# A change to a kernel

A Trainium2 kernel in raw Bass. Each change is traced through the code before it is run; then its result is given, and at the end why.

## The inputs

From the reference program:

~~~python
D_MODEL = 1024
BATCH = 1
SEQ = 512
DEPTH = 2
DEC_BATCH = 1
DEC_SEQ = 1024
PAST_LEN = 128
GRID_W = 64
BLOCK = 128
HEAD_DIM = 64
CONV_DIM = D_MODEL // 2
CONV_WIDTH = 31
WIN_HEADS = (D_MODEL // 2) // HEAD_DIM
WIN_KV_HEADS = 2
WINDOW = 128
ROT_DIM_B = HEAD_DIM // 4
ROPE_THETA_B = 500000.0
AX_HEADS = D_MODEL // HEAD_DIM
AX_KV_HEADS = 4
ROPE_THETA_C = 10000.0
N_EXPERTS = 16
D_EXPERT = D_MODEL
CAPACITY_FACTOR = 2
ALPHA = (2 * DEPTH) ** 0.25
BETA = (8 * DEPTH) ** -0.25
N_EVEN = (DEPTH + 1) // 2
N_ODD = DEPTH // 2
AB_Q = WIN_HEADS * HEAD_DIM
AB_KV = WIN_KV_HEADS * HEAD_DIM
AB_IN = 2 * CONV_DIM + AB_Q + 2 * AB_KV
C_Q = AX_HEADS * HEAD_DIM
C_KV = AX_KV_HEADS * HEAD_DIM
C_IN = C_Q + 2 * C_KV
LN_EPS = 1e-5
RMS_EPS = 1e-6
kernel_name = 'hybrid_conv_window_axial_ec_encoder'
_drawn_inputs = setup_inputs
def setup_inputs(seed: int = 0) -> dict:
    key = jax.random.key(seed)
    ks = jax.random.split(key, 24)
    nrm = jax.random.normal
    f32 = jnp.float32
    d = D_MODEL
    return {
        'x_prompt': nrm(ks[0], (BATCH, SEQ, d), f32),
        'x_sample': nrm(ks[1], (DEC_BATCH, DEC_SEQ, d), f32),
        'ab_w_in': nrm(ks[2], (N_EVEN, d, AB_IN), f32) * d ** -0.5,
        'ab_conv_w': nrm(ks[3], (N_EVEN, CONV_WIDTH, CONV_DIM), f32) * CONV_WIDTH ** -0.5,
        'ab_conv_b': nrm(ks[4], (N_EVEN, CONV_DIM), f32) * 0.02,
        'ab_conv_ln_g': 1.0 + 0.02 * nrm(ks[5], (N_EVEN, CONV_DIM), f32),
        'ab_conv_ln_b': 0.02 * nrm(ks[6], (N_EVEN, CONV_DIM), f32),
        'ab_sink': nrm(ks[7], (N_EVEN, WIN_HEADS), f32),
        'ab_w_out': nrm(ks[8], (N_EVEN, CONV_DIM + AB_Q, d), f32) * (CONV_DIM + AB_Q) ** -0.5 * BETA,
        'c_w_in': nrm(ks[9], (N_ODD, d, C_IN), f32) * d ** -0.5,
        'c_q_norm': 1.0 + 0.02 * nrm(ks[10], (N_ODD, HEAD_DIM), f32),
        'c_k_norm': 1.0 + 0.02 * nrm(ks[11], (N_ODD, HEAD_DIM), f32),
        'c_w_out': nrm(ks[12], (N_ODD, C_Q, d), f32) * C_Q ** -0.5 * BETA,
        'ln1_g': 1.0 + 0.02 * nrm(ks[13], (DEPTH, d), f32),
        'ln1_b': 0.02 * nrm(ks[14], (DEPTH, d), f32),
        'moe_router': nrm(ks[15], (DEPTH, d, N_EXPERTS), f32) * d ** -0.5,
        'moe_w_gate': nrm(ks[16], (DEPTH, N_EXPERTS, d, D_EXPERT), f32) * d ** -0.5,
        'moe_w_up': nrm(ks[17], (DEPTH, N_EXPERTS, d, D_EXPERT), f32) * d ** -0.5,
        'moe_w_down': nrm(ks[18], (DEPTH, N_EXPERTS, D_EXPERT, d), f32) * D_EXPERT ** -0.5 * BETA,
        'ln2_g': 1.0 + 0.02 * nrm(ks[19], (DEPTH, d), f32),
        'ln2_b': 0.02 * nrm(ks[20], (DEPTH, d), f32),
    }
def setup_inputs(seed=0):
    import zlib
    import numpy as np
    out = dict(_drawn_inputs(seed))
    spreads = {}
    factors = {'ab_conv_b': 8.0,
     'ab_conv_ln_g': 8.0,
     'ab_conv_ln_b': 8.0,
     'ab_sink': 45.566,
     'c_q_norm': 8.0,
     'c_k_norm': 8.0}
    for name, (base, spread) in spreads.items():
        noise = np.random.default_rng([zlib.crc32(name.encode()), seed]).standard_normal(out[name].shape)
        drawn = base * np.exp(spread * noise) if base else spread * noise
        out[name] = __import__('jax').numpy.asarray(drawn.astype(out[name].dtype))
    for name, factor in factors.items():
        out[name] = (out[name] * factor).astype(out[name].dtype)
    return out
~~~

## The kernel

This version passes the check below. Parts that the changes do not touch are left out, as marked.

~~~python
from contextlib import ExitStack, contextmanager
import numpy as np
import concourse.bass as bass
from concourse import mybir
P = 128
D = 1024
KD = D // P
SEQ = (512, 1024)
GROUP_TILES = tuple(s // P for s in SEQ)
GROUP_FIRST = (0, GROUP_TILES[0])
TILES = sum(GROUP_TILES)
TOK = TILES * P
HALF = 512
DEPTH = 2
DH = 64
# ... lines 16 to 18 left out
WIN_H, WIN_KV = 8, 2
WIN_Q, WIN_KVD = WIN_H * DH, WIN_KV * DH
AB_IN = 2 * CONV + WIN_Q + 2 * WIN_KVD
ROT = DH // 4
AX_H, AX_KV = 16, 4
# ... lines 24 to 26 left out
EXPERTS = 16
CAP = tuple(2 * s // EXPERTS for s in SEQ)
SLOTS = sum(CAP)
# ... lines 30 to 34 left out
PROMPT_ROW = 32
# ... lines 36 to 43 left out
        self.eng, self.sem, self.base, self.here = eng, sem, 0, 0
# ... lines 45 to 61 left out
class Tile:
    def __init__(self, i, n):
        self.t, self.pair, self.slot = i * 2 + n, i + n // 2, n % 2
        self.i, self.n = i, n
    def next(self, by=1):
        return Tile(self.i, self.n + by)
# ... lines 68 to 77 left out
class Core:
# ... lines 79 to 90 left out
    def sb(self, name, shape, dt=F32):
# ... lines 92 to 96 left out
    def sem(self, name):
        self.count += 1
        self.sems.append(self.nc.alloc_semaphore(f"{name}_{self.count}"))
        return self.sems[-1]
    def block(self):
        return self.nc.Block()
def row_broadcast(vector, parts=P):
    return vector.rearrange("(o n) -> o n", o=1).to_broadcast([parts, vector.shape[0]])
# ... lines 105 to 118 left out
def project_conv_window(c, m, glu, keys, values):
    nc = c.nc
    QK = WIN_Q + WIN_KVD
    QK2 = QK + WIN_KVD
    with c.stage():
        w = c.sb("w_in", [P, KD, AB_IN])
        ident = c.sb("ident", [P, P])
        x = c.sb("x", [P, 2, D])
        rope = c.sb("rope", [P, 2, 2 * ROT])
        xT = c.sb("xT", [P, 2, D])
# ... lines 129 to 134 left out
        ident_in, qkv_in, w_in, x_in = c.sem("ident_in"), c.sem("qkv_in"), c.sem("w_in"), [c.sem("x_in0"), c.sem("x_in1")]
# ... lines 136 to 139 left out
        with c.block() as block:
            @block.sync
            def _(sp):
                def load(a):
                    sp.dma_start(x[:, a.slot, :], m["x"][bass.ds(a.t * P, P), :]).then_inc(x_in[a.slot], 16)
                    sp.dma_start(rope[:, a.slot, :], m["rope_b"][bass.ds(a.t * P, P), :]).then_inc(x_in[a.slot], 16)
# ... lines 146 to 230 left out
            def _(v):
                s = Steps(v, dve)
                nc.vector.memset(keys[:], 0.0).then_inc(zero, 1)
                nc.vector.memset(values[:], 0.0).then_inc(zero, 1)
# ... lines 235 to 237 left out
                heads = QK // DH
                with s.loop(TILES // 2, 2 * 7) as i:
                    for u in range(2):
# ... lines 241 to 257 left out
                        nc.vector.tensor_copy(qk[:, u, QK + DH:QK2], qk[:, u, WIN_Q:WIN_Q + DH]).then_inc(qk_ready, 1)
# ... lines 259 to 261 left out
def window_and_taps(c, m, keys, values, glu, conv, cat):
    nc = c.nc
    G = WIN_H // WIN_KV
# ... lines 265 to 272 left out
    with c.stage():
        ident = c.sb("ident", [P, P])
# ... lines 275 to 286 left out
        loaded, q_in = c.sem("loaded"), [c.sem(f"q_in{u}") for u in range(TURN)]
        scores, masked, bias, expd, pT_done, pT_act, pT_dve, o_done, o_ready, oT_done, oT_out, dve, tapped, scaled, summed = (
            c.sem(n) for n in ("scores", "masked", "bias", "expd", "pT_done", "pT_act", "pT_dve", "o_done", "o_ready",
                               "oT_done", "oT_out", "dve", "tapped", "scaled", "summed"))
        CUT = 2 * HALF
        with c.block() as block:
            @block.sync
            def _(sp):
                sp.dma_start(ident[:], m["ident"]).then_inc(loaded, 16)
                sp.dma_start(sink[:, 0, :], row_broadcast(m["ab_sink"][0])).then_inc(loaded, 16)
# ... lines 297 to 331 left out
            def _(pe):
                pe.wait_ge(loaded, 64)
                def turn(i, at_last):
                    def qk(n):
# ... lines 336 to 339 left out
                        for h in range(G):
                            head = kv * G + h
                            last = nc.tensor.matmul(s_ps[:, h * HALF:h * HALF + NK], q[:, u % TURN, (head // 2) * P:(head // 2 + 1) * P],
                                                    keys[:, place[kv, head % 2], bass.ds((i * TURN + u) * P, NK)], start=True, stop=True)
                        last.then_inc(scores, 1)
                    def pv(n):
# ... lines 346 to 359 left out
                        for h in range(G):
                            head = kv * G + h
# ... lines 362 to 384 left out
            def _(v):
# ... lines 386 to 390 left out
                def turn(i, at_last):
# ... lines 392 to 407 left out
                    def soft(n):
                        u, kv, b = unit(n)
                        v.wait_ge(scores, i * UNITS + n + 1)
# ... lines 411 to 422 left out
                        nc.vector.tensor_tensor(mx[:, b, 3, :], snk, mx[:, b, 1, :], ALU.subtract).then_inc(bias, 1)
# ... lines 424 to 448 left out
            def _(act):
# ... lines 450 to 454 left out
                def turn(i, at_last):
# ... lines 456 to 473 left out
                    def after(n):
                        u, kv, b = unit(n)
                        act.wait_ge(pT_done, i * UNITS + n + 3)
                        nc.scalar.activation(pT[:, b, 0:CUT], t_ps[:, 0:CUT], ACT.Copy).then_inc(pT_act, 1)
                    def out(u):
                        act.wait_ge(oT_done, i * TURN + u + 1 + TURN)
                        nc.scalar.activation(cat[:, CT:2 * CT, bass.ds((i * TURN + u) * P, P)],
                                             t_ps[:, 0:WIN_Q].rearrange("p (c n) -> p c n", c=CT), ACT.Copy).then_inc(oT_out, 1)
# ... lines 482 to 492 left out
def norm_channels(c, m, acc, cat):
    nc = c.nc
    with c.stage():
# ... lines 496 to 501 left out
        loaded, dve, const = c.sem("loaded"), c.sem("dve"), c.sem("const")
        mean_done, centred, squared, var_done, rooted, normed, cat_done = (
            c.sem(n) for n in ("mean_done", "centred", "squared", "var_done", "rooted", "normed", "cat_done"))
        chunks = TOK // HALF
        with c.block() as block:
# ... lines 507 to 515 left out
            def _(v):
                s = Steps(v, dve)
                v.wait_ge(loaded, 32)
                for n in range(chunks):
                    part = acc[:, :, n * HALF:(n + 1) * HALF]
                    v.wait_ge(mean_done, n + 1)
                    for ct in range(CT):
                        nc.vector.tensor_tensor(part[:, ct, :], part[:, ct, :], mean_ps[:, n * HALF:(n + 1) * HALF], ALU.subtract).then_inc(centred, 1)
# ... lines 524 to 551 left out
            def _(act):
# ... lines 553 to 558 left out
                        act.wait_ge(var_done, n - 1)
                    nc.scalar.activation(sq[:, n % 2], part, ACT.Square).then_inc(squared, 1)
                    act.wait_ge(var_done, n + 1)
                    nc.scalar.activation(rstd[:, n, :], var_ps[:], ACT.Sqrt, bias=eps[:]).then_inc(rooted, 1)
                for n in range(chunks):
                    part = acc[:, :, n * HALF:(n + 1) * HALF]
                    act.wait_ge(normed, CT * (n + 1))
# ... lines 566 to 575 stand in the diff
        ident = c.sb("ident", [P, P])
        gain, shift = c.sb("gain", [P, D]), c.sb("shift", [P, D])
        ah, al = (spare[:, (KD + 2 * n) * D:(KD + 2 * n + 2) * D].rearrange("p (u k n) -> p u k n", u=2, k=KD) for n in range(2))
        x = c.sb("x", [P, 2, D])
        row = c.sb("row", [P, D])
        stats, mv = c.sb("stats", [P, 12]), c.sb("mv", [P, 4])
# ... lines 582 to 591 stand in the diff
                               "neg_ready", "exp_done", "prob_ready", "rT_done", "aff_ready", "dve", "const"))
        x1_out = [c.sem("x1_out0"), c.sem("x1_out1")]
        with c.block() as block:
            @block.sync
# ... lines 596 to 614 stand in the diff
                        sp.wait_ge(res_done, at.t + 1)
                        load(at)
            @block.gpsimd
            def _(pool):
                pool.memset(half[:], -0.5).then_inc(const, 1)
                pool.wait_ge(const, 1)
                with pool.Fori(0, TILES // 2) as i:
# ... lines 622 to 626 left out
            def _(pe):
                def products(at, h, arriving):
# ... lines 629 to 632 left out
                    for k in range(KD):
                        if arriving:
                            pe.wait_ge(w_low, k + 1)
                        for n, (one, other) in enumerate(((ah, wh), (ah, wl), (al, wh))):
# ... lines 637 to 640 left out
                def step(at, product, following, normed, routed):
# ... lines 642 to 653 left out
                    if normed:
                        pe.wait_ge(tables_in, 64)
                        pe.wait_ge(x1_ready, before.t + 1)
                        for k in range(KD):
                            last = nc.tensor.transpose(t_ps[:, k * P:(k + 1) * P], x1[:, before.slot, k * P:(k + 1) * P], ident[:])
                        last.then_inc(xT_done, 1)
                    if routed:
                        pe.wait_ge(prob_ready, old.t + 2)
                        pe.wait_ge(aff_ready, old.t + 1)
                        nc.tensor.transpose(rT_ps[0:EXPERTS, 0:P], prob[:], ident[:]).then_inc(rT_done, 1)
                tile_steps(pe.Fori(0, TILES // 2 - 2), step)
            @block.vector
            def _(v):
                s = Steps(v, dve)
                def low(a):
                    v.wait_ge(a_high, a.t + 1)
                    nc.vector.tensor_tensor(al[:, a.slot, :, :], cat[:, :, bass.ds(a.t * P, P)], ah[:, a.slot, :, :].bitcast(F32), ALU.subtract).then_inc(a_low, 1)
                def step(at, product, following, normed, routed):
                    new, old = at.next(-1), at.next(-2)
                    if normed:
                        v.wait_ge(y_done, new.t + 3)
                        v.wait_ge(a_in[new.slot], new.pair * 16 + 16)
                        nc.vector.scalar_tensor_tensor(row[:], x[:, new.slot, :], ALPHA, y_ps[new.slot][:], ALU.mult, ALU.add).then_inc(res_done, 1)
# ... lines 677 to 680 left out
                        layer_norm_rows(nc, s, row[:], x1[:, new.slot, :], stats, mv, gain[:], shift[:], var_ready, rstd_ready, new.t).then_inc(x1_ready, 1)
                    if following:
                        low(at.next())
                    if routed:
                        v.wait_ge(r_done, old.t + 1)
                        nc.vector.tensor_reduce(pr[:, 0:1], r_ps[:, 0:EXPERTS], AX.X, ALU.max, negate=True).then_inc(neg_ready, 1)
                        v.wait_ge(exp_done, old.t + 1)
                        s.link(nc.vector.reciprocal(pr[:, 2:3], pr[:, 1:2]))
                        nc.vector.tensor_scalar(prob[:], prob[:], pr[:, 2:3], None, ALU.mult).then_inc(prob_ready, 1)
                v.sem_inc(res_done, 2)
# ... lines 691 to 697 stand in the diff
                tile_steps(s.loop(TILES // 2 - 2, 2 * (5 + 1)), step)
            @block.scalar
            def _(act):
                def high(a):
                    act.wait_ge(y_done, a.t + 1)
                    nc.scalar.activation(ah[:, a.slot, :, :], cat[:, :, bass.ds(a.t * P, P)], ACT.Copy).then_inc(a_high, 1)
                def step(at, product, following, normed, routed):
# ... lines 705 to 707 left out
                    if normed:
                        act.wait_ge(x1_ready, new.t + 1)
                        act.wait_ge(x1_out[new.slot], new.pair * 32 + 32)
                        nc.scalar.activation(ax1[:, new.slot, :], x1[:, new.slot, :], ACT.Copy, scale=ALPHA).then_inc(ax_ready, 1)
                        act.dma_start(m["x1"][bass.ds(new.t * P, P), :], x1[:, new.slot, :]).then_inc(x1_out[new.slot], 16)
                        act.wait_ge(ax_ready, new.t + 3)
                        act.dma_start(m["acc"][bass.ds(new.t * P, P), :], ax1[:, new.slot, :]).then_inc(x1_out[new.slot], 16)
# ... lines 715 to 718 left out
                    if normed:
                        act.wait_ge(xT_done, new.t + 3)
                        nc.scalar.activation(xT[:], t_ps[:], ACT.Copy).then_inc(xT_ready, 1)
                    if routed:
                        act.wait_ge(rT_done, old.t + 2)
                        nc.scalar.activation(affinity[:, bass.ds(old.t * P, P)], rT_ps[0:EXPERTS, 0:P], ACT.Copy).then_inc(aff_ready, 1)
                act.sem_inc(xT_done, 2)
                act.sem_inc(y_done, 2)
                act.sem_inc(ax_ready, 2)
                act.sem_inc(aff_ready, 1)
                act.sem_inc(rT_done, 1)
# ... lines 730 to 737 stand in the diff
                for u in range(2):
                    act.wait_ge(x1_out[u], 32 * (TILES // 2) + 32)
def experts(c, m, layer, affinity):
    nc = c.nc
    R = PROMPT_ROW + EXPERTS
    N = SEQ[1]
# ... lines 744 to 746 left out
    RAW, SPLIT = 4, 4
# ... lines 748 to 751 left out
    with c.stage():
        ident = c.sb("ident", [P, P])
        gates, rows = c.sb("gates", [P, 2 * PROMPT_ROW]), c.sb("rows", [P, 2 * PROMPT_ROW], U32)
# ... lines 755 to 758 left out
        raw = c.sb("raw", [P, RAW, 4 * D])
# ... lines 760 to 763 left out
        xT = c.sb("xT", [P, 2, KD, 2, SLOTS], F32R)
# ... lines 765 to 770 left out
        loaded, zeroed, chosen, listed, padded = (c.sem(n) for n in ("loaded", "zeroed", "chosen", "listed", "padded"))
        w_in = [c.sem(f"w_in{n}") for n in range(RAW)]
        x_in = [c.sem("x_in0"), c.sem("x_in1")]
        gids_ready, sids_ready, high_ready, low_ready, piece_done, turned, xh_ready, xT_ready = (
            c.sem(n) for n in ("gids_ready", "sids_ready", "high_ready", "low_ready", "piece_done", "turned", "xh_ready", "xT_ready"))
        cross_ready = c.sem("cross_ready")
        summed, silu_ready, h_made, hi_ready, h_ready, yl_ready, ys_ready, yp_ready, added, dve = (
            c.sem(n) for n in ("summed", "silu_ready", "h_made", "hi_ready", "h_ready", "yl_ready", "ys_ready", "yp_ready", "added", "dve"))
        turn_done = c.sem("turn_done")
# ... lines 780 to 800 left out
        with c.block() as block:
            @block.sync
            def _(sp):
                sp.dma_start(ident[:], m["ident"]).then_inc(loaded, 16)
                gate_up = [m[n].rearrange("l e (k p) f -> (l e) p k f", p=P) for n in ("moe_w_gate", "moe_w_up")]
                down = m["moe_w_down"].rearrange("l e (h k p) d -> (l e) p h k d", p=P, k=2)
                with sp.Fori(0, PAIRS) as i:
                    for u in range(2):
                        which = bass.ds(i * 2 + (u + layer * EXPERTS), 1)
                        for chunk in range(CHUNKS):
                            n = u * CHUNKS + chunk
                            sp.wait_ge(low_ready, i * (2 * PIECES) + 2 * n + 2)
                            for part in range(2):
# ... lines 814 to 819 left out
                                sp.dma_start(to, src).then_inc(w_in[n % RAW], 16)
# ... lines 821 to 859 left out
            def _(pe):
# ... lines 861 to 873 left out
                nc.tensor.transpose(y_ps[:, 64:64 + R], wheref[:], ident[0:R, 0:R]).then_inc(listed, 1)
# ... lines 875 to 878 left out
                def pair(i, at_last):
                    for u in range(2):
                        e = i * 2 + u
                        pe.wait_ge(xT_ready, e * QUADS + QUADS)
                        for f in range(GU):
                            pe.wait_ge(low_ready, e * PIECES + f + 1 + 2 * RAW)
                            pe.wait_ge(summed, e * KD + f + 1)
                            wh, wl = split_view(high, f), split_view(low, f)
# ... lines 887 to 902 left out
                        for n in range(GU, PIECES):
                            pe.wait_ge(low_ready, e * PIECES + n + 1 + 2 * RAW)
                            wh, wl = split_view(high, n), split_view(low, n)
# ... lines 906 to 935 left out
            def _(act):
                def split(e, n):
                    chunk = n // 2
                    if n % 2 == 0:
                        i, u = e
                        at = u * CHUNKS + chunk
                        act.wait_ge(w_in[at % RAW], i * (2 * CHUNKS // RAW * 32) + (at // RAW * 32 + 32))
                    act.wait_ge(piece_done, (e[0] * 2 + e[1]) * PIECES + n + 1)
                    at = e[1] * PIECES + n
                    nc.scalar.activation(split_view(high, at), piece_view(at), ACT.Copy).then_inc(high_ready, 1)
                def turn(u, first, q):
                    act.wait_ge(turned, first + q + 1)
                    nc.scalar.activation(xT[:, u, 2 * q:2 * q + 2, 0, :], turned_view(q), ACT.Copy).then_inc(xh_ready, 1)
# ... lines 949 to 953 left out
                def pair(i, at_last):
                    for u in range(2):
                        e = i * 2 + u
                        for n in range(PIECES):
                            if n < GU:
                                act.wait_ge(piece_done, e * PIECES + n + 1 + SPLIT)
                                act.wait_ge(summed, e * KD + n + 2)
                                nc.scalar.activation(cross[:], sides(n)[:, :, SLOTS:2 * SLOTS], ACT.Copy).then_inc(cross_ready, 1)
                            if 0 < n <= GU:
                                act.wait_ge(h_made, e * KD + n)
                                nc.scalar.activation(hT[:, n - 1, 0:SLOTS], h[:, (n - 1) % 2, :], ACT.Copy).then_inc(hi_ready, 1)
# ... lines 965 to 974 left out
                        nc.scalar.activation(yl[:], yp_ps[PC:2 * PC, :], ACT.Copy, scale=gsel[PC:2 * PC, u, 1:2]).then_inc(yl_ready, 1)
                        act.wait_ge(turn_done, e + 2)
                        nc.scalar.activation(ys, y_ps[:], ACT.Copy, scale=gsel[:, u, 0:1]).then_inc(ys_ready, 1)
                pairs_of(act, pair)
            @block.vector
            def _(v):
# ... lines 981 to 987 left out
                def split(e, u, n):
                    v.wait_ge(high_ready, e * PIECES + n + 1)
                    at = u * PIECES + n
                    nc.vector.tensor_tensor(split_view(low, at), piece_view(at), split_view(high, at).bitcast(F32), ALU.subtract).then_inc(low_ready, 1)
                def turn(u, first, q):
                    v.wait_ge(xh_ready, first + q + 1)
                    nc.vector.tensor_tensor(xT[:, u, 2 * q:2 * q + 2, 1, :], turned_view(q),
                                            xT[:, u, 2 * q:2 * q + 2, 0, :].bitcast(F32), ALU.subtract).then_inc(xT_ready, 1)
                def rest_of_h(e, n):
# ... lines 997 to 999 left out
                    nc.vector.tensor_tensor(hT[:, n, SLOTS + PC:2 * SLOTS], hf[:, 0:SC], hT[:, n, 0:SC].bitcast(F32), ALU.subtract).then_inc(h_ready, 1)
# ... lines 1001 to 1018 left out
                nc.vector.tensor_scalar(wheref[0:EXPERTS, :], wheref[0:EXPERTS, :], float(SEQ[0]), None, ALU.add).then_inc(chosen, 1)
# ... lines 1020 to 1053 left out
def project_axial(c, m, keys, values):
    nc = c.nc
    QK = AX_Q + AX_KVD
# ... lines 1057 to 1059 left out
    with c.stage():
        w = c.sb("w_in", [P, KD, C_IN])
        ident = c.sb("ident", [P, P])
        gain, shift = c.sb("gain", [P, D]), c.sb("shift", [P, D])
# ... lines 1064 to 1066 left out
        x2 = c.sb("x2", [P, 2, D])
# ... lines 1068 to 1070 left out
        xT = c.sb("xT", [P, D])
# ... lines 1072 to 1076 left out
        tables_in, rope_in, w_in, r_in, x2_out, q_out = c.sem("tables_in"), c.sem("rope_in"), [c.sem(f"w_in{k}") for k in range(KD)], [c.sem("r_in0"), c.sem("r_in1")], [c.sem("x2_out0"), c.sem("x2_out1")], [c.sem("q_out0"), c.sem("q_out1")]
        const, dve, var_ready, rstd_ready, x2_ready, xT_done, xT_ready, qkv_done, copied, squared, ms_ready, rms_ready = (
            c.sem(n) for n in ("const", "dve", "var_ready", "rstd_ready", "x2_ready", "xT_done", "xT_ready", "qkv_done", "copied",
                               "squared", "ms_ready", "rms_ready"))
        rotated, high_ready, parts_ready, qkT_done, qT_ready = (
            c.sem(n) for n in ("rotated", "high_ready", "parts_ready", "qkT_done", "qT_ready"))
# ... lines 1083 to 1086 left out
        with c.block() as block:
            @block.sync
            def _(sp):
                sp.dma_start(gain[:], row_broadcast(m["ln2_g"][0])).then_inc(tables_in, 16)
                sp.dma_start(shift[:], row_broadcast(m["ln2_b"][0])).then_inc(tables_in, 16)
                sp.dma_start(norm2[:, 0, :], row_broadcast(m["c_q_norm"][0])).then_inc(tables_in, 16)
                sp.dma_start(norm2[:, 1, :], row_broadcast(m["c_k_norm"][0])).then_inc(tables_in, 16)
                sp.dma_start(ident[:], m["ident"]).then_inc(tables_in, 16)
                def load(a):
                    sp.dma_start(r[:, a.slot, :], m["acc"][bass.ds(a.t * P, P), :]).then_inc(r_in[a.slot], 16)
# ... lines 1097 to 1099 left out
                for k in range(KD):
                    sp.dma_start(w[:, k, :], m["c_w_in"][0][k * P:(k + 1) * P, :]).then_inc(w_in[k], 16)
# ... lines 1102 to 1124 left out
            def _(pe):
# ... lines 1126 to 1138 left out
                def step(a, products, following, rotary, old):
                    if old:
                        turn_qk(a.next(-2), 0)
                    for n in range(C_IN // HALF):
                        if products:
# ... lines 1144 to 1146 left out
                            for k in range(KD):
                                if not rotary:
                                    pe.wait_ge(w_in[k], 16)
# ... lines 1150 to 1157 left out
                pe.wait_ge(tables_in, 80)
# ... lines 1159 to 1161 left out
            def _(act):
                def copy_x(a):
                    act.wait_ge(x2_ready, a.t + 3)
                    act.dma_start(m["x2"][bass.ds(a.t * P, P), :], x2[:, a.slot, :]).then_inc(x2_out[a.slot], 16)
                    act.wait_ge(xT_done, a.t + 3)
                    nc.scalar.activation(xT[:], xT_ps[:], ACT.Copy).then_inc(xT_ready, 1)
                def copy_qkv(a):
# ... lines 1169 to 1171 left out
                    nc.scalar.activation(qk[:], qkv_ps[:, 0:QK], ACT.Copy).then_inc(copied, 1)
# ... lines 1173 to 1175 left out
                def high(a):
                    act.wait_ge(rotated, a.t + 1)
                    act.wait_ge(qkT_done, a.t * 2 + 1)
                    heads = qk[:].rearrange("p (h d) -> p h d", d=DH)
                    nc.scalar.activation(q_parts[:, :, 0, :], heads[:, 0:AX_H, :], ACT.Copy)
                    nc.scalar.activation(k_parts[:, :, 0, :], heads[:, AX_H:HEADS, :], ACT.Copy)
                    nc.scalar.activation(k_parts[:, :, 1, :], heads[:, AX_H:HEADS, :], ACT.Copy).then_inc(high_ready, 1)
# ... lines 1183 to 1218 left out
            def _(v):
                s = Steps(v, dve)
                heads = qk[:].rearrange("p (h d) -> p h d", d=DH)
                def norm(a):
# ... lines 1223 to 1225 left out
                    layer_norm_rows(nc, s, r[:, a.slot, :], x2[:, a.slot, :], stats, mv, gain[:], shift[:], var_ready, rstd_ready, a.t).then_inc(x2_ready, 1)
                def rotate(a):
# ... lines 1228 to 1230 left out
                    nc.vector.tensor_scalar(ms[:, 0, :], ms[:, 0, :], 1.0 / DH, RMS_EPS, ALU.mult, ALU.add).then_inc(ms_ready, 1)
                    v.wait_ge(rms_ready, a.t + 1)
                    s.link(nc.vector.tensor_tensor(heads, heads, ms[:, 1, :].rearrange("p (h o) -> p h o", o=1).to_broadcast([P, HEADS, DH]), ALU.mult))
                    for n, lo, hi in ((0, 0, AX_H), (1, AX_H, HEADS)):
                        s.add(nc.vector.tensor_tensor(heads[:, lo:hi, :], heads[:, lo:hi, :], norm2[:, n:n + 1, :].to_broadcast([P, hi - lo, DH]), ALU.mult))
                    s.settle()
                    cos = rope[:, bass.ds(a.t, 1), 0:DH].to_broadcast([P, HEADS, DH])
                    s.add(nc.vector.tensor_tensor(ra[:], heads, cos, ALU.mult))
                    for axis in range(2):
                        lo = axis * DH // 2
                        mid, hi = lo + DH // 4, lo + DH // 2
                        for b, e, x, y in ((lo, mid, mid, hi), (mid, hi, lo, mid)):
                            sin = rope[:, bass.ds(a.t, 1), DH + b:DH + e].to_broadcast([P, HEADS, e - b])
                            s.add(nc.vector.tensor_tensor(rb[:, :, b:e], heads[:, :, x:y], sin, ALU.mult))
                    s.settle()
                    nc.vector.tensor_tensor(heads, ra[:], rb[:], ALU.add).then_inc(rotated, 1)
                    v.wait_ge(high_ready, a.t + 1)
                    nc.vector.tensor_tensor(q_parts[:, :, 1, :], heads[:, 0:AX_H, :], q_parts[:, :, 0, :].bitcast(F32), ALU.subtract)
                    for n in range(2):
                        last = nc.vector.tensor_tensor(k_parts[:, :, 2 + n, :], heads[:, AX_H:HEADS, :], k_parts[:, :, 0, :].bitcast(F32), ALU.subtract)
# ... lines 1251 to 1253 left out
                        norm(a.next())
                    if rotary:
                        rotate(a.next(-1))
                v.wait_ge(tables_in, 80)
                v.sem_inc(x2_ready, 2)
                v.sem_inc(xT_done, 2)
# ... lines 1260 to 1266 stand in the diff
    AHEAD = 2
    NB = 4
    with c.stage():
        ident = c.sb("ident", [P, P])
        q = c.sb("q", [P, 2, SET * P], F32R)
        p = c.sb("p", [P, NB, SEQ[1]])
        pT = c.sb("pT", [P, 2, SEQ[1] // P, SET, P])
# ... lines 1274 to 1279 stand in the diff
            first, tiles = GROUP_FIRST[g], GROUP_TILES[g]
            run(first, 0, 0, False)
            run(first, 1, 1, False)
            with eng.Fori(0, tiles - 2) as i:
                run(i + (first + 1), 0, 2, False)
                run(i + (first + 1), 1, 2, False)
            run(first + tiles - 1, 0, 2, False)
            run(first + tiles - 1, 1, 2, True)
        def set_before(tile, side):
            return (tile, 0) if side == 1 else (tile - 1, 1)
        def number(tile, side, n=0):
            return tile * AX_H + (side * SET + n)
        with c.block() as block:
# ... lines 1293 to 1302 stand in the diff
                pe.sem_inc(pT_done, NB)
                pe.sem_inc(pv_done, 2)
                pe.wait_ge(loaded, 16)
                for g in range(len(SEQ)):
                    nk, first = SEQ[g], GROUP_FIRST[g]
                    def qk(tile, side, n):
                        if n >= SET:
                            tile, side, n = (tile, 1, n - SET) if side == 0 else (tile + 1, 0, n - SET)
                        if n == 0:
                            pe.wait_ge(q_in[side], tile * 16 + 16)
                        pe.wait_ge(expd, number(tile, side, n + 1))
                        for b in range(nk // HALF):
                            at = first * P + b * HALF
                            for part in range(2):
                                last = nc.tensor.matmul(s_ps[n % 2][:, b * HALF:(b + 1) * HALF], q[:, side, n * P:(n + 1) * P],
                                                        keys[:, 2 * (2 * side + n // SHARE) + part, at:at + HALF], start=(part == 0), stop=(part == 1))
                        last.then_inc(scores, 1)
                    def turn(tile, side, n):
                        pe.wait_ge(p_ready, number(tile, side, n + 1))
                        pe.wait_ge(pT_ready, number(tile, side, n + 1))
                        for k in range(nk // P):
                            last = nc.tensor.transpose(t_ps[:, k * P:(k + 1) * P], p[:, n % NB, k * P:(k + 1) * P], ident[:])
                        last.then_inc(pT_done, 1)
                    def pv(tile, side, k):
                        if k == 0:
                            pe.wait_ge(o_out, tile * 2 + side + 1)
                        for kv in range(2):
                            last = nc.tensor.matmul(o_ps[side][DH * kv:DH * (kv + 1), :], values[:, first + k, (2 * side + kv) * DH:(2 * side + kv + 1) * DH],
# ... lines 1331 to 1344 left out
                    pe.wait_ge(pT_ready, number(first + GROUP_TILES[g], 0, 1))
# ... lines 1346 to 1348 left out
            def _(v):
                v.sem_inc(pT_ready, 1)
                for g in range(len(SEQ)):
                    nk, first = SEQ[g], GROUP_FIRST[g]
                    def top(tile, side, n):
                        v.wait_ge(scores, number(tile, side, n + 1 + 2 * SET))
                        nc.vector.tensor_reduce(col[:, n % NB, 0:1], s_ps[n % 2][:, 0:nk], AX.X, ALU.max, negate=True).then_inc(top_ready, 1)
                    def invert(tile, side, n):
                        v.wait_ge(expd, number(tile, side, n + 3))
                        nc.vector.reciprocal(col[:, n % NB, 2:3], col[:, n % NB, 1:2]).then_inc(inverse, 1)
                    def copy(tile, side, n):
                        v.wait_ge(pT_done, number(tile, side, n + 1 + NB))
# ... lines 1361 to 1376 left out
            def _(act):
                act.sem_inc(expd, 2)
                act.sem_inc(o_out, 2)
                for g in range(len(SEQ)):
                    nk, first = SEQ[g], GROUP_FIRST[g]
                    def exps(tile, side, n):
                        act.wait_ge(top_ready, number(tile, side, n + 1))
                        act.wait_ge(pT_done, number(tile, side, n + 1))
                        nc.scalar.activation(p[:, n % NB, 0:nk], s_ps[n % 2][:, 0:nk], ACT.Exp, bias=col[:, n % NB, 0:1],
                                             accum_out=col[:, n % NB, 1:2]).then_inc(expd, 1)
                    def norm(tile, side, n):
                        act.wait_ge(inverse, number(tile, side, n + 1))
                        nc.scalar.activation(p[:, n % NB, 0:nk], p[:, n % NB, 0:nk], ACT.Copy, scale=col[:, n % NB, 2:3]).then_inc(p_ready, 1)
                    def out(tile, side):
                        act.wait_ge(pv_done, tile * 2 + side + 3)
                        nc.scalar.activation(cat[:, SHARE * side:SHARE * (side + 1), bass.ds(tile * P, P)],
                                             o_ps[side][:].rearrange("p (j n) -> p j n", j=SHARE), ACT.Copy).then_inc(o_out, 1)
# ... lines 1394 to 1402 left out
def final_norm(c, m):
    nc = c.nc
    RING = 4
    with c.stage():
        gain, shift = c.sb("gain", [P, D]), c.sb("shift", [P, D])
        r, y = c.sb("r", [P, RING, D]), c.sb("y", [P, RING, D])
        stats, mv, half = c.sb("stats", [P, 12]), c.sb("mv", [P, 4]), c.sb("minus_half", [P, 1])
        loaded, r_in, y_out = c.sem("loaded"), [c.sem(f"r_in{u}") for u in range(RING)], [c.sem(f"y_out{u}") for u in range(RING)]
        dve, var_ready, rstd_ready, gained, y_ready, const = (c.sem(n) for n in ("dve", "var_ready", "rstd_ready", "gained", "y_ready", "const"))
        turns = TILES // RING
        with c.block() as block:
            @block.sync
            def _(sp):
                sp.dma_start(gain[:], row_broadcast(m["ln2_g"][1])).then_inc(loaded, 16)
                sp.dma_start(shift[:], row_broadcast(m["ln2_b"][1])).then_inc(loaded, 16)
# ... lines 1418 to 1423 left out
            def _(pool):
# ... lines 1425 to 1429 left out
                def add(t, u):
                    pool.wait_ge(gained, t + 1 + RING)
                    pool.tensor_tensor(y[:, u, :], y[:, u, :], shift[:], ALU.add).then_inc(y_ready, 1)
# ... lines 1433 to 1442 left out
            def _(v):
                s = Steps(v, dve)
                v.wait_ge(loaded, 32)
                with s.loop(turns, RING * 4) as i:
                    for u in range(RING):
# ... lines 1448 to 1450 left out
                        layer_norm_rows(nc, s, r[:, u, :], y[:, u, :], stats, mv, gain[:], None, var_ready, rstd_ready, t).then_inc(gained, 1)
            @block.scalar
            def _(act):
                for u in range(RING):
                    act.sem_inc(y_out[u], 16)
                with act.Fori(0, turns) as i:
# ... lines 1457 to 1461 left out
def trunk(nc, m):
    m = dict(m)
    for name in ("x1", "x2", "acc", "qT"):
        m[name] = nc.dram_tensor(f"rows_{name}", (TOK, D), F32).ap()
    m["qT_parts"] = nc.dram_tensor("rows_qT_parts", (TOK, 2 * AX_Q), F32).ap()
    c = Core(nc)
    with c.stage():
        affinity = c.sb("affinity", [EXPERTS, TOK])
        with c.stage():
            cat = c.sb("cat", [P, KD, TOK])
            with c.stage():
                keys, values = c.sb("keys", [P, 2 * WIN_KV, TOK + 2 * P]), c.sb("values", [P, TILES + 2, WIN_KVD])
                glu = c.sb("glu", [P, CT, TOK])
                project_conv_window(c, m, glu, keys, values)
                conv = c.sb("conv", [P, CT, TOK])
# ... lines 1477 to 1490 stand in the diff
    f32 = np.float32
    a = {n: np.ascontiguousarray(inputs[n]) for n in
         ("ab_w_in", "ab_sink", "ab_w_out", "c_w_in", "c_q_norm", "c_k_norm", "c_w_out", "ln1_g", "ln1_b",
          "moe_router", "moe_w_gate", "moe_w_up", "moe_w_down", "ln2_g", "ln2_b")}
    a["x"] = np.concatenate([np.asarray(inputs["x_prompt"]).reshape(-1, D), np.asarray(inputs["x_sample"]).reshape(-1, D)])
    a["conv_w"] = np.ascontiguousarray(np.asarray(inputs["ab_conv_w"])[0].reshape(TAPS, CT, P).transpose(2, 1, 0))
    for n, name in (("conv_b", "ab_conv_b"), ("conv_g", "ab_conv_ln_g"), ("conv_beta", "ab_conv_ln_b")):
        a[n] = np.ascontiguousarray(np.asarray(inputs[name])[0].reshape(CT, P).T)
    a["ident"] = np.eye(P, dtype=f32)
    pos = np.concatenate([np.arange(n) for n in SEQ])
# ... lines 1501 to 1508 left out
    a["rope_c"] = table(angles(pos // GRID_W, DH // 2, 10000.0), angles(pos % GRID_W, DH // 2, 10000.0))
    mask = np.zeros((TILES, P, 3 * P), f32)
    for g, n in enumerate(SEQ):
# ... lines 1512 to 1515 left out
    a["mask"] = mask.reshape(TILES * P, 3 * P)
# ... lines 1517 to 1527 left out
~~~

## The check

Each version is built for the chip and then run in the instruction-level simulator with its race detector on. The run must end, and the outputs must be finite and agree with the reference within bounds. A version can fail by a data race, a semaphore race, a deadlock, NaN or inf, wrong values, a read of memory that it has not written, or a refusal by the build. The simulator fills memory that was never written with NaN and refuses most reads of bytes that still belong to an earlier tile.

## Change 1, to the kernel above

~~~diff
--- before.py
+++ after.py
@@ -566,10 +566,17 @@
                     for ct in range(CT):
                         nc.scalar.activation(cat[:, ct, n * HALF:(n + 1) * HALF], part[:, ct, :], ACT.Silu,
                                              bias=par[:, 1, ct:ct + 1], scale=par[:, 0, ct:ct + 1]).then_inc(cat_done, 1)
-def project_out(c, m, layer, w_out, x_src, cat, affinity, spare):
+def out_weight_rows(m, layer, k):
+    w_out = m["ab_w_out"][0] if layer == 0 else m["c_w_out"][0]
+    heads = [2 * k + side if layer == 0 else k // 4 * 8 + side * 4 + k % 4 for side in range(2)]
+    return [w_out[head * DH:(head + 1) * DH, :] for head in heads]
+def early_weight(keys, k):
+    return keys[:, 2 * k:2 * k + 2, 0:SEQ[0]]
+def project_out(c, m, layer, early, x_src, cat, affinity, spare):
     nc = c.nc
     with c.stage():
         raw = c.sb("w_raw", [P, 2, D])
+        EARLY = len(early)
         wh = c.sb("w_high", [P, KD, D], F32R)
         wl = spare[:, 0:KD * D].rearrange("p (k n) -> p k n", k=KD)
         wr = c.sb("router", [P, KD, EXPERTS])
@@ -582,10 +589,15 @@
         half = c.sb("minus_half", [P, 1])
         x1, ax1 = c.sb("x1", [P, 2, D]), c.sb("ax1", [P, 2, D])
         xT = c.sb("xT", [P, D])
+        late = [raw[:, 0, :], raw[:, 1, :], x1[:, 0, :], x1[:, 1, :], ax1[:, 0, :], ax1[:, 1, :], row[:], xT[:]]
+        def raw_weight(k):
+            return early[k] if k < EARLY else late[k - EARLY]
+        def as_raw(k, view):
+            return view if k >= EARLY else view.rearrange("p (j n) -> p j n", n=early[k].shape[2])
         prob, pr = c.sb("prob", [P, EXPERTS]), c.sb("prob_stats", [P, 4])
         y_ps, t_ps = [c.ps("y_ps0", D), c.ps("y_ps1", D)], c.ps("t_ps", D)
         r_ps, rT_ps = c.ps("r_ps", HALF), c.ps("rT_ps", HALF)
-        tables_in, w_in, a_in = c.sem("tables_in"), [c.sem("w_in0"), c.sem("w_in1")], [c.sem("a_in0"), c.sem("a_in1")]
+        tables_in, w_in, a_in = c.sem("tables_in"), [c.sem(f"w_in{k}") for k in range(KD)], [c.sem("a_in0"), c.sem("a_in1")]
         w_high, w_low, a_high, a_low = c.sem("w_high"), c.sem("w_low"), c.sem("a_high"), c.sem("a_low")
         y_done, res_done, var_ready, rstd_ready, x1_ready, ax_ready, xT_done, xT_ready, r_done, neg_ready, exp_done, prob_ready, rT_done, aff_ready, dve, const = (
             c.sem(n) for n in ("y_done", "res_done", "var_ready", "rstd_ready", "x1_ready", "ax_ready", "xT_done", "xT_ready", "r_done",
@@ -596,19 +608,15 @@
             def _(sp):
                 def load(a):
                     sp.dma_start(x[:, a.slot, :], x_src[bass.ds(a.t * P, P), :]).then_inc(a_in[a.slot], 16)
-                for k in range(KD):
-                    if k >= 2:
-                        sp.wait_ge(w_low, k - 1)
-                    for side in range(2):
-                        head = 2 * k + side if layer == 0 else k // 4 * 8 + side * 4 + k % 4
-                        sp.dma_start(raw[DH * side:DH * (side + 1), k % 2, :], w_out[head * DH:(head + 1) * DH, :]).then_inc(w_in[k % 2], 16)
-                    if k == 1:
-                        sp.dma_start(wr[:], m["moe_router"][layer].rearrange("(k p) n -> p k n", p=P)).then_inc(tables_in, 16)
-                        sp.dma_start(ident[:], m["ident"]).then_inc(tables_in, 16)
-                        sp.dma_start(gain[:], row_broadcast(m["ln1_g"][layer])).then_inc(tables_in, 16)
-                        sp.dma_start(shift[:], row_broadcast(m["ln1_b"][layer])).then_inc(tables_in, 16)
-                        load(Tile(0, 0))
-                        load(Tile(0, 1))
+                for k in range(EARLY, KD):
+                    for side, rows in enumerate(out_weight_rows(m, layer, k)):
+                        sp.dma_start(raw_weight(k)[DH * side:DH * (side + 1), :], rows).then_inc(w_in[k], 16)
+                load(Tile(0, 0))
+                sp.dma_start(ident[:], m["ident"]).then_inc(tables_in, 16)
+                sp.dma_start(gain[:], row_broadcast(m["ln1_g"][layer])).then_inc(tables_in, 16)
+                sp.dma_start(shift[:], row_broadcast(m["ln1_b"][layer])).then_inc(tables_in, 16)
+                sp.dma_start(wr[:], m["moe_router"][layer].rearrange("(k p) n -> p k n", p=P)).then_inc(tables_in, 16)
+                load(Tile(0, 1))
                 with sp.Fori(0, TILES // 2 - 1) as i:
                     for n in range(2):
                         at = Tile(i, 2 + n)
@@ -691,7 +699,7 @@
                 v.sem_inc(prob_ready, 1)
                 for k in range(KD):
                     v.wait_ge(w_high, k + 1)
-                    nc.vector.tensor_tensor(wl[:, k, :], raw[:, k % 2, :], wh[:, k, :].bitcast(F32), ALU.subtract).then_inc(w_low, 1)
+                    nc.vector.tensor_tensor(as_raw(k, wl[:, k, :]), raw_weight(k), as_raw(k, wh[:, k, :]).bitcast(F32), ALU.subtract).then_inc(w_low, 1)
                     if k == 0:
                         low(Tile(0, 0))
                 v.wait_ge(tables_in, 64)
@@ -730,8 +738,9 @@
                 for u in range(2):
                     act.sem_inc(x1_out[u], 32)
                 for k in range(KD):
-                    act.wait_ge(w_in[k % 2], k // 2 * 32 + 32)
-                    nc.scalar.activation(wh[:, k, :], raw[:, k % 2, :], ACT.Copy).then_inc(w_high, 1)
+                    if k >= EARLY:
+                        act.wait_ge(w_in[k], 32)
+                    nc.scalar.activation(as_raw(k, wh[:, k, :]), raw_weight(k), ACT.Copy).then_inc(w_high, 1)
                     if k == 0:
                         high(Tile(0, 0))
                 tile_steps(act.Fori(0, TILES // 2 - 2), step)
@@ -1260,7 +1269,7 @@
                 v.sem_inc(parts_ready, 1)
                 norm(Tile(0, 0))
                 tile_steps(s.loop(turns - 2, 2 * (5 + 9)), step)
-def axial_attention(c, m, keys, values, cat):
+def axial_attention(c, m, keys, values, cat, early):
     nc = c.nc
     SET = AX_H // 2
     SHARE = SET // 2
@@ -1274,6 +1283,7 @@
         col = c.sb("col", [P, NB, 4])
         s_ps, t_ps, o_ps = [c.ps("s_ps0", SEQ[1]), c.ps("s_ps1", SEQ[1])], c.ps("t_ps", SEQ[1]), [c.ps("o_ps0", HALF), c.ps("o_ps1", HALF)]
         loaded, q_in = c.sem("loaded"), [c.sem("q_in0"), c.sem("q_in1")]
+        weights_in = c.sem("weights_in")
         scores, top_ready, expd, inverse, p_ready, pT_done, pT_ready, pv_done, o_out = (
             c.sem(n) for n in ("scores", "top_ready", "expd", "inverse", "p_ready", "pT_done", "pT_ready", "pv_done", "o_out"))
         def schedule(eng, g, run):
@@ -1293,10 +1303,21 @@
             @block.sync
             def _(sp):
                 sp.dma_start(ident[:], m["ident"]).then_inc(loaded, 16)
-                with sp.Fori(0, TILES) as t:
+                def load(t):
                     for side in range(2):
                         sp.wait_ge(scores, number(t, side, SET))
                         sp.dma_start(q[:, side, :].bitcast(F32), m["qT_parts"][bass.ds(t * P, P), side * SET * P:(side + 1) * SET * P]).then_inc(q_in[side], 16)
+                with sp.Fori(0, GROUP_TILES[0]) as t:
+                    load(t)
+                with sp.Fori(GROUP_TILES[0], GROUP_TILES[0] + 2) as t:
+                    load(t)
+                sp.wait_ge(scores, number(GROUP_TILES[0], 0, 2 * SET))
+                for k in range(len(early)):
+                    for side, rows in enumerate(out_weight_rows(m, 1, k)):
+                        sp.dma_start(early[k][DH * side:DH * (side + 1)], rows.rearrange("p (j n) -> p j n", j=2)).then_inc(weights_in, 16)
+                with sp.Fori(GROUP_TILES[0] + 2, TILES) as t:
+                    load(t)
+                sp.wait_ge(weights_in, 32 * len(early))
             @block.tensor
             def _(pe):
                 pe.sem_inc(scores, 2 * SET)
@@ -1477,14 +1498,16 @@
                 window_and_taps(c, m, keys, values, glu, conv, cat)
                 norm_channels(c, m, conv, cat)
             spare = c.sb("spare", [P, (KD + 4) * D], F32R)
-            project_out(c, m, 0, m["ab_w_out"][0], m["x"], cat, affinity, spare[:])
+            project_out(c, m, 0, [], m["x"], cat, affinity, spare[:])
         experts(c, m, 0, affinity)
         with c.stage():
+            under_keys = nc.alloc_sbuf_tensor_at("under_keys", [P, 2 * AX_KV, TOK], F32, offset=nc.sbuf_base)
             keys, values = c.sb("keys", [P, 2 * AX_KV, TOK], F32R), c.sb("values", [P, TILES, AX_KVD])
             project_axial(c, m, keys, values)
             cat = c.sb("cat", [P, KD, TOK])
-            axial_attention(c, m, keys, values, cat)
-            project_out(c, m, 1, m["c_w_out"][0], m["x2"], cat, affinity, keys[:].rearrange("p k n -> p (k n)"))
+            early = [early_weight(under_keys, k) for k in range(4)]
+            axial_attention(c, m, keys, values, cat, early)
+            project_out(c, m, 1, early, m["x2"], cat, affinity, keys[:].rearrange("p k n -> p (k n)"))
         experts(c, m, 1, affinity)
         final_norm(c, m)
 def host_arrays(inputs):
~~~

### Trace

1. The hunks in order.
 - `out_weight_rows`, `early_weight`: pick DRAM rows, and the view `keys[:, 2k:2k+2, 0:512]`.
 - `project_out`: the parameter `early` replaces `w_out`. `EARLY = len(early)`, and `late` lists eight [P, D] views of raw, x1, ax1, row and xT. `w_in` grows from 2 to 8 semaphores.
 - Its sync queue: weights k = EARLY..7 are loaded without waits, then tables and tiles.
 - Its vector queue: the `wl` subtraction reads `raw_weight(k)`.
 - Its scalar queue: `w_in[k]` is waited for only when k >= EARLY.
 - `axial_attention`: new `weights_in`. The q loop is split into 0..3, 4..5 and 6..11, with the early DMAs after tile 5.
 - `trunk`: `under_keys` is an F32 tensor at `nc.sbuf_base`, and `early` has 4 views.

2. Layer 0, EARLY = 0. `raw_weight(k) = late[k]`, k = 0..7, so eight distinct 4 KiB rows: raw0, raw1, x1 0/1, ax1 0/1, row, xT. Each `w_in[k]` gets 2 x 16 = 32, and `act.wait_ge(w_in[k], 32)` meets only the full count. Partitions 0..63 and 64..127 are both filled from [64, 1024] rows. `as_raw` returns the view itself for k >= 0, so `early[k]` is never indexed.

3. Can a late buffer be overwritten before vector reads it? The vector engine writes `row` in `step` with `normed`, after its preamble of eight subtractions in the same queue. Reads of row (k = 6) precede k = 7, `v.wait_ge(tables_in, 64)` and a wait on `y_done, new.t + 3`. Tile 0's `y_done` is preloaded by 2, so it waits for 3, the first real product. That product needs `w_low, k + 1` up to 8 in the arriving form, and w_low 8 implies that w_low 7 came earlier, as all come from the in-order vector engine. The row write is therefore ordered after both readers: w_high precedes w_low. The same chain covers x1, written by `layer_norm_rows` after row.
 - `ax1` is written by scalar after `x1_ready`, new.t + 1, which follows `row`, hence w_low 8.
 - `xT` is written by scalar after `xT_done, new.t + 3`, whose transpose waits for `x1_ready`. That is ordered after w_low 8 too.
 - `x1_out` counts are untouched. No DMA other than the weights writes x1 or ax1.

4. Is product at tile 0 arriving for both halves h? Lines 629 to 632 are left out, but `if arriving: pe.wait_ge(w_low, k + 1)` runs over all k for the first product. A completion of `y_done` for tile 0 follows k = 7 in whichever half carries it.

5. Stage entry for the late loads, which now touch x1, ax1, row and xT at once. The stage's earlier tenants are other stages' tensors. The old code loaded raw, x, gain and the others at the start of the block too, with no wait, so stage ends must order blocks. In layer 0 a preceding block's DMA in flight would be a hazard only if that block did not wait for it. In layer 1 the previous block, attention, has q loads (waited by pe through `q_in`), ident (`loaded`), and early weights (`sp.wait_ge(weights_in, 32 * len(early))` = 128). Each early k gives 2 x 16, so four give 128. This closes.

6. Queue order in sync: `load(Tile(0,0))`, four table DMAs of 16 = 64, `load(Tile(0,1))`. `v.wait_ge(tables_in, 64)` and `pe.wait_ge(tables_in, 64)` need all four. `a_in[slot]` waits `new.pair*16+16`. One DMA per slot is in flight: the next is behind `res_done, at.t + 1`. res_done is preloaded by 2, so tile 2 waits for 3, i.e. tile 0 consumed. Unchanged.

7. Space: nothing is allocated new in `project_out`, as `late` reuses it. `under_keys` uses `alloc_sbuf_tensor_at` with an explicit offset; whether that moves `sbuf_base` is the question. It is placed at `nc.sbuf_base` just before `keys` is allocated. If `c.sb` allocates at `nc.sbuf_base` with no padding, the two coincide. `keys` is 8 x 1536 x 4 = 49152 bytes, the same size. The lines of `c.sb` (92 to 96) are left out. The name `under_keys` signals an alias, and the explicit offset form takes no allocation from the stack. If it had, a further 48 KiB would be taken. The printed lines do not settle this.

8. Semantics of the alias. Early views lie at `keys[:, 2k:2k+2, 0:512]`, k = 0..3: all 8 key rows, columns 0..511, the prompt group. Keys are read by `keys[:, 2*(2*side + n//SHARE) + part, at:at+HALF]` with `at = first*P + b*HALF`. Group 0: first = 0, nk = 512, columns 0..511. Group 1: first = 4, at = 512 or 1024, columns 512..1535. So after the last group 0 QK, columns 0..511 are dead.

9. When do the early DMAs start? `sp.wait_ge(scores, number(4, 0, 16))` = 4*16 + 16 = 80. scores is preloaded with 2*SET = 16, and each head adds one, so 80 means 64 heads done, which is 4 tiles x 16: all of group 0. The order of qk on pe is head order (n >= SET rolls to the next set), and MATMULs complete in program order by the Trainium skill's page on TensorE. Group 0's 64 heads are done exactly at 80. But might the lookahead in the last step of group 0 run `qk` for tile 4 under group 0's `nk`? `run(..., True)` flags the last set, and any lookahead past the group would have to use its nk and would read columns 0..511 for tile 4. That would be wrong in the passing code too, since scores need columns 512 up. The count thus separates the groups.

10. Does the sync queue stall on this wait? Before it, `load(4)` and `load(5)`: load(4) side 0 waits `number(4,0,8)` = 72, 56 heads done; side 1 waits `number(4,1,8)` = 64+8+8 = 80, 64 heads. load(5) side 0 waits 88, that is 72 heads: tile 4 side 0 done, needing q(4, 0), already loaded. load(5) side 1 waits 96: 80 heads, needing q(4,1), loaded. So sync reaches the weights after 80 heads; the wait for 80 is already met. The weights do not wait on anything later, so load(6) follows directly. The three Fori ranges cover 0..3, 4..5 and 6..11, twelve in total. Only the unused wait is redundant. Does it form a semaphore race? scores has one incrementer, pe, and increases only. Closed.

11. q_in waits: `tile*16 + 16` per side, one DMA per tile. Next q DMA of a side is issued only after that set's QK, which waited for the former. No counts shared in flight.

12. Race detector: keys were written in `project_axial` under the name `keys`, the early DMA writes `under_keys`, with a block end between. Reads by pe of group 0 precede scores 80, on which sync has waited. Group 1 reads touch columns 512 up: disjoint bytes, since each key row is 6144 bytes and early takes bytes 0..2047 of it. Any bytes beyond? `early[k][64*side:64*side+64]` is [64, 2, 512], source [64, 1024] viewed as "p (j n)" j=2, n=512. Shapes agree.

13. The dtype: `under_keys` is F32, and the DMA is F32 to F32. If it went through `keys` in F32R it would need a bitcast; the Trainium skill's DMA page says a float32r destination always casts, which is SWDGE only. This alias avoids that.

14. Layer 1 preamble: scalar reads `early[k]` for k < 4 without a wait. The sync wait of 128 ended before the block end. `as_raw(k, wh[:, k, :])` is [P, 1024] as [P, 2, 512]: `early[k].shape[2]` = 512. Input [P,2,512], output [P,2,512]. For vector: output `wl[:, k, :]` rearranged the same. Line k=0 is followed by `high(Tile(0,0))`, which writes `ah`.

15. Now the danger: `spare` is keys itself, `keys[:].rearrange("p k n -> p (k n)")`, 12288 words. `wl` is words 0..8191, and `ah`, `al` are words (8+2n)*1024: ah 8192..10239, al 10240..12287. The early weights lie in the same memory. Early k, row pair: row r starts at word 1536*r, so k = 0 occupies 0..511 and 1536..2047; k = 1: 3072..3583, 4608..5119; k = 2: 6144..6655, 7680..8191; k = 3: 9216..9727, 10752..11263.

16. Overwrites: `wl[:, k]` is words 1024k..1024k+1023. wl0 writes 0..1023 while reading early 0 at 0..511 and 1536..2047. Output j=0 (words 0..511) is written from input 0..511, same address element by element; output 512..1023 comes from 1536..2047. In place at identical addresses for the first half, then disjoint. `tensor_tensor` has no 2-port mode, so order is straightforward. wl1 writes 1024..2047: early 0's second half at 1536 is finished with, because wl0 precedes and w_high 1 did. Early 1 (3072, 4608) is hit by wl3 and wl4, after wl1. Early 2 (6144, 7680) is hit by wl6 and wl7, after wl2. Early 3: 9216..9727 and 10752..11263 are in ah and al.

17. ah slot 0 = 8192..9215, with KD*P = 1024 words, slot 1 = 9216..10239. al slot 0 = 10240..11263, slot 1 = 11264..12287. In the preamble, scalar `high(Tile(0, 0))` after k = 0 writes slot 0: 8192..9215. Early 3's first half starts at 9216: untouched. Vector `low(Tile(0, 0))` after k = 0 writes al slot 0: 10240..11263. Early 3's second half is 10752..11263: inside it. Does anything defer that?

18. Vector order: k = 0: wl0, then `low(Tile(0, 0))`, which waits `a_high` 1, then writes `al[:, 0]`. Vector's k = 3 subtraction reads `raw_weight(3)` = early[3], later in the same queue, so the second half has been replaced by the low parts of cat. Scalar's k = 3 copy reads early[3] after `high`; nothing orders it with `low`. `w_low` is not waited on by scalar in the printed preamble, and `low` needs only `a_high`. Check the slot: `al[:, a.slot, :, :]` with u = 2, k = 8, n = 128: word 10240 + slot*1024. Confirmed, slot 0 = 10240..11263. Row 7 of keys starts at 7*1536 = 10752. The overlap is 512 words, all of early 3's second half.

19. The names differ: `keys` for al and `under_keys` for early, at the same offset only if the alias holds. With the alias at 0 offset relative to keys, the overlap stands. Scalar's read of early 3 (k = 3) and vector's write in `low` run on different engines with no wait between: scalar goes k = 1, 2, 3 without any wait. `low` starts just after `a_high`, exactly when scalar begins k = 1. It is an unordered access pair, and even in lucky timing vector's wl3 reads overwritten values and yields wrong low parts.

20. Ranking: the unordered pair is on every schedule; a race detector reports it before outputs are compared. Wrong values would follow if it were not reported. The remaining risk to this forecast is a true address other than assumed, which the left-out allocator lines do not show. The forecast is a data race between `low(Tile(0, 0))` writing `al` and the ScalarE copy of `early[3]`.

Verdict before the run: it fails with a data race (chance of passing: 7 in 100).

### Result

The version failed with a data race.

~~~text
RaceCondition: Single-core race (core 0)
WRITE(keys_205) without proper synchronization with prior op READ(under_keys_8264) which is Activation instruction #1691, but this WRITE is only synchronized with Activation instructions through #1688.
Prior Instruction I-13176 : ACT Activation out=[dt.float32r@w_high_286_set+3072:[[8192, 128], [1, 1024]]] in=[dt.float32@under_keys_8264_set+9216:[[12288, 128], [1536, 2], [1, 512]], 0, 1, 0] func=ActivationFunctionType.Copy  update:S[w_high_317]++1
Current Instruction I-12909 : DVE TensorTensor wait:S[a_high_319]>=1 out=[dt.float32r@keys_205_set+10240:[[12288, 128], [1, 1024]]] in=[dt.float32@cat_261_set:[[12288, 128], [1536, 8], [1, 128]], dt.float32@keys_205_set+8192:[[12288, 128], [1, 1024]]] op=AluOpType.subtract  update:S[a_low_320]++1
~~~

## Trying a fix

Step 18 found this fault. The current line is `low(Tile(0, 0))`, writing +10240 after `a_high` 1, synchronized through #1688; the prior line is the k = 3 copy #1691, reading `early[3]` from +9216 with second run at +10752. Only `early[3]` reaches into `ah` and `al`.

~~~diff
--- before.py
+++ after.py
@@ -1506,5 +1506,5 @@
             project_axial(c, m, keys, values)
             cat = c.sb("cat", [P, KD, TOK])
-            early = [early_weight(under_keys, k) for k in range(4)]
+            early = [early_weight(under_keys, k) for k in range(3)]
             axial_attention(c, m, keys, values, cat, early)
             project_out(c, m, 1, early, m["x2"], cat, affinity, keys[:].rearrange("p k n -> p (k n)"))
~~~

Three views end at word 8191, below `ah` and `al`. This also removes the clash of `early[3]`'s first half with `ah` slot 1 at 9216, which `high(Tile(0, 1))` may write while VectorE still needs it. Weight 3 joins the late loads, whose indices 0..4 fit the eight buffers; `w_in[3]` gets 32, and `weights_in` is 96 on both sides. Each `wl` write follows both readers of the early words it covers. A hidden later fault is the remaining risk. Chance of passing: 88 in 100.

The patched version failed with a data race.

~~~text
RaceCondition: Single-core race (core 0)
WRITE(keys_205) without proper synchronization with prior op READ(under_keys_8264) which is DVE instruction #2651, but this WRITE is only synchronized with DVE instructions through #2650.
Prior Instruction I-12907 : DVE TensorTensor wait:S[w_high_317]>=1 out=[dt.float32r@keys_205_set:[[12288, 128], [1, 1024]]] in=[dt.float32@under_keys_8264_set:[[12288, 128], [1536, 2], [1, 512]], dt.float32@w_high_286_set:[[8192, 128], [1, 1024]]] op=AluOpType.subtract  update:S[w_low_318]++1
Current Instruction I-12911 : DVE TensorTensor wait:S[w_high_317]>=2 out=[dt.float32r@keys_205_set+1024:[[12288, 128], [1, 1024]]] in=[dt.float32@under_keys_8264_set+3072:[[12288, 128], [1536, 2], [1, 512]], dt.float32@w_high_286_set+1024:[[8192, 128], [1, 1024]]] op=AluOpType.subtract  update:S[w_low_318]++1
~~~

### A second try, on top of the first

The first fault is gone: the write at +10240 no longer appears, and a second one that it hid now shows. The prior line is the k = 0 subtraction #2651, which reads `early[0]` at words 0..511 and 1536..2047. The current line is the k = 1 subtraction, which writes `wl` 1024..2047 and so covers 1536..2047. It waits only for `w_high` 2, which ScalarE gives without waiting for VectorE, so completion is known only through #2650. Step 16 took queue order as enough. The change's `raw_weight(k)` put the source under `wl`. The same slip waits at k = 3 and 4 over `early[1]`, and at 6 and 7 over `early[2]`. A repair must show each subtraction that reads an early view complete before a later one writes over its words; a wait for `w_low` k does so at all of them.

~~~diff
--- before.py
+++ after.py
@@ -700,4 +700,6 @@
                 for k in range(KD):
                     v.wait_ge(w_high, k + 1)
+                    if k > 0:
+                        v.wait_ge(w_low, k)
                     nc.vector.tensor_tensor(as_raw(k, wl[:, k, :]), raw_weight(k), as_raw(k, wh[:, k, :]).bitcast(F32), ALU.subtract).then_inc(w_low, 1)
                     if k == 0:
~~~

`w_low` rises once per subtraction, so before subtraction k the count k means all earlier ones have finished reading. ScalarE's copies of the same words precede them through `w_high`. The wait is met by earlier work of the same queue and cannot deadlock, and later increments are ordered after it. `ah` and `al` hold no early words now. A further overlap in the layer 1 block or after it could still appear, though none is visible. Chance of passing: 88 in 100.

The patched version passed the check.

The run confirms that the two patches together close both races; it did not test the `w_low` wait with four early views, and the patched version was not run on a chip. The faults are cured, but the wait also holds at k = 2 and 5 and throughout layer 0, where it protects nothing. Weight 3 loses its early load. The first try's sentence that each `wl` write follows both readers held for VectorE by queue order alone, which the check does not accept. That try's write by `high(Tile(0, 1))` rests on left-out lines for its call.

## Why change 1 failed

The code decides this: a buffer may be overwritten only after its last reader has finished, whatever name each side uses for the bytes. Before the change the weights came through `raw`, a tensor apart from `wl`, `ah` and `al`, so `low(Tile(0, 0))` could run early, and `sp.wait_ge(w_low, k - 1)` guarded the reuse of `raw` itself.

A chip would be harmed. Even if ScalarE copied first, VectorE itself executes `low` before its k = 3 subtraction, which then reads low parts of `cat` as weights.

The second race follows the same rule within one engine. The check does not take queue order as proof that an earlier VectorE read has finished when a later VectorE instruction writes those bytes. It asks for a wait or an explicit drain that shows the read complete, and `w_high` counts ScalarE's copies alone. No run shown here tells whether a chip would be harmed by this second pair, so the `w_low` wait is shown only to satisfy the check.

The trace in hindsight. The forecast was right. Steps 17 and 18 decided it. Steps 7 and 19 rested on the left-out allocator lines; the message settles the alias, since it compares accesses across both names. Step 9 partly leaned on the passing code for the lookahead at the group's end, with lines left out. Step 16 closed the VectorE writes over early words by queue order alone. The run after the first try refutes that for this check, at the write of `wl` 1, and the patched version waits for `w_low` there.

To carry over. When prefetched data is laid under a buffer that another stage reuses as scratch, write out the word ranges of every scratch view and of every prefetched piece. Then check that each scratch write, including one issued early in the preamble, follows the last read of the piece by any other instruction, on every engine, by a wait on that reader's count or on a count raised only after that read is known complete, or by an explicit drain where the two share an engine. The check asks for this even where reader and writer are two VectorE instructions in one queue.
